# A change to a kernel

A Trainium2 kernel in Tile for eight cores. Each change is traced through the code before it is run; then its result is given, and at the end why.

## The inputs

From the reference program:

~~~python
D_MODEL = 2048
BATCH = 1
SEQ = 256
DEPTH = 2
GRID_W = 64
CTX_LEN = 256
HEAD_DIM = 128
NA_HEADS = 8
NA_WIDTH = NA_HEADS * HEAD_DIM
NA_KH_MAX = 8
NA_KW = 16
S5_WIDTH = 1024
S5_GROUP = 16
S5_GROUPS = S5_WIDTH // S5_GROUP
S5_STATE = 64
DT_MIN = 1e-3
DT_MAX = 1e-1
GQA_HEADS = 16
GQA_KV_HEADS = 4
GQA_WIDTH = GQA_HEADS * HEAD_DIM
GQA_KV_WIDTH = GQA_KV_HEADS * HEAD_DIM
ROPE_THETA = 10000.0
Q_BLOCK = 128
EVEN_IN = 4 * NA_WIDTH + 2 * S5_WIDTH
EVEN_OUT = NA_WIDTH + S5_WIDTH
ODD_IN = 2 * GQA_WIDTH + 2 * GQA_KV_WIDTH
DN_ALPHA = (2 * DEPTH) ** 0.25
DN_BETA = (8 * DEPTH) ** -0.25
LN_EPS = 1e-6
RMS_EPS = 1e-6
kernel_name = "hybrid_natten_s5_gqa_flow_backbone"
~~~

## The kernel

This version passes the check below. Parts that the changes do not touch are left out, as marked.

~~~python
import math
import numpy as np
import concourse.bass as bass
import concourse.tile as tile
from concourse import mybir
BF = mybir.dt.bfloat16
F16 = mybir.dt.float16
F32 = mybir.dt.float32
F32R = mybir.dt.float32r
ALU = mybir.AluOpType
ACT = mybir.ActivationFunctionType
AX = mybir.AxisListType
ALLC = ("core_a", "core_b", "hbm")
GROUPS = [list(range(8))]
MAGIC = 12582912.0
ALPHA = 4.0 ** 0.25
ZS = 2.0 ** -8
MS = 2.0 ** -6
def input_shard_spec():
    return {
        "ev_w_out": (None, None, ALLC),
        "od_w_out": (None, None, ALLC),
        "s5_glu_w": (None, None, ALLC),
        "s5_glu_b": (None, ALLC),
        "s5_d": (None, ALLC),
        "na_rpb": (None, ALLC, None, None),
        "s5_a_re": (None, None, ALLC, None),
        "s5_a_im": (None, None, ALLC, None),
        "s5_log_dt": (None, None, ALLC),
# ... lines 30 to 34 left out
def _consts():
    w = np.arange(64)
    cs = np.clip(w - 8, 0, 48)
    m = (w[None] >= cs[:, None]) & (w[None] < cs[:, None] + 16)
    mask = np.where(m, 0.0, -1e30).astype(np.float32)
    mask = np.concatenate([mask[::-1], mask[::-1]], 0).copy()
# ... lines 41 to 52 left out
    rope = rope.reshape(2, 128, 2, 128).transpose(1, 0, 2, 3).copy()
# ... lines 54 to 70 left out
    big[:, 345:409] = mask
    big[0:4, 409:539] = sel
    big[1, 539:667] = big[3, 539:667] = 1.0
    import ml_dtypes
    identb = np.eye(128).astype(ml_dtypes.bfloat16)
    return dict(big=big, rope=rope, identb=identb)
def kernel(tc, ins, outs):
# ... lines 78 to 83 stand in the diff
    def dma3(out, in_):
        return nc.gpsimd.dma_start(out=out, in_=in_)
    def dma2(out, in_):
        return nc.scalar.dma_start(out=out, in_=in_)
    ENG = mybir.EngineType
    with tc.sbuf_pool(name="sb", bufs=1) as P, tc.psum_pool(name="ps", bufs=1) as PP, tc.manual_schedule(engines={ENG.PE, ENG.DVE, ENG.Activation, ENG.Pool, ENG.SP}):
        def pt(dt=BF):
            return PP.tile([128, 1024 if dt != F32 else 512], dt, name="pt", tag="pt", bufs=2)
        def pa():
            return PP.tile([128, 512], F32, name="pa", tag="pa", bufs=3)
        def pay():
            return PP.tile([128, 512], F32, name="pay", tag="pay", bufs=1)
# ... lines 96 to 98 left out
        def sm(shape, dt=F32, tg=None):
            _n[0] += 1
            nm = "sm" + str(_n[0])
            return P.tile(shape, dt, name=nm, tag=tg or nm)
        def tt(eng, o, a, b, op):
            eng.tensor_tensor(out=o, in0=a, in1=b, op=op)
        def hold(tile_ap, dep_ap):
            V.tensor_copy(tile_ap, dep_ap)
        xs = P.tile([128, 4, 256], BF, name="xs", tag="xs")
        dma(xs[:, 0:2, :], ins["ctx"][0].rearrange("(t p) n -> p t n", p=128)[:, :, bass.ds(pid * 256, 256)])
        dma(xs[:, 2:4, :], ins["x"][0].rearrange("(t p) n -> p t n", p=128)[:, :, bass.ds(pid * 256, 256)])
        identb = P.tile([128, 128], BF, name="identb")
        dident = nc.inline_tensor(C["identb"])
        dma2(identb[:], dident[:])
        cc = P.tile([128, 2, 16], BF, name="cc")
# ... lines 114 to 119 left out
        s5a = P.tile([8, 3, 128], BF, name="s5a")
        dma3(s5a[:, 0, :], ins["s5_a_re"].rearrange("o d (G h) p -> (o d G) (h p)", h=2))
        dma3(s5a[:, 1, :], ins["s5_a_im"].rearrange("o d (G h) p -> (o d G) (h p)", h=2))
        s5l = P.tile([8, 2], BF, name="s5l")
        dma3(s5l[:], ins["s5_log_dt"].rearrange("o d (G h) -> (o d G) h", h=2))
        s5c = P.tile([128, 2, 2, 64], BF, name="s5c")
        s5b = P.tile([128, 2, 8, 16], BF, name="s5b")
        adab = P.tile([1, 2, 3, 256], BF, name="adab")
        def load_ada(l, s, dep=None):
            t_ = P.tile([128, 16, 256], BF, name="aw", tag="ada", bufs=2)
            if dep is not None:
                hold(t_[0:1, 0, 0:1], dep)
            dma(t_[:], ins["ada_w"][l].rearrange("(p k) n -> p k n", p=128)[:, :, bass.ds(pid * 256 + s * 2048, 256)])
# ... lines 133 to 135 left out
        dma(adab[:], ins["ada_b"].rearrange("l (s n) -> l s n", s=3)[:, :, bass.ds(pid * 256, 256)].unsqueeze(0))
        secs = dict(q=0, k=1, v=2, ga=3, u=4, gb=5)
        wkq = P.tile([128, 2, 16, 128], BF, name="wkq", tag="W8a")
        wuv = P.tile([128, 2, 16, 128], BF, name="wuv", tag="W8b")
        wgg = P.tile([128, 2, 16, 128], BF, name="wgg", tag="W8c")
        wsec = dict(k=wkq[:, 0], q=wkq[:, 1], u=wuv[:, 0], v=wuv[:, 1], gb=wgg[:, 0], ga=wgg[:, 1])
        def load_w(s, dep=None):
            if dep is not None:
                hold(wsec[s][0:1, 0, 0:1], dep)
            dma(wsec[s], ins["ev_w_in"][0].rearrange("(k p) n -> p k n", p=128)[:, :, bass.ds(pid * 128 + 1024 * secs[s], 128)])
        load_w("u")
        s5d = P.tile([128, 1], BF, name="s5d")
        glub = P.tile([128, 1], BF, name="glub")
        lnr = P.tile([4, 2, 128], BF, name="lnr")
        warm = sm([1, 1])
        onesb = P.tile([128, 1], BF, name="onesb")
# ... lines 152 to 154 left out
        one4 = P.tile([1, 4], BF, name="one4")
        V.memset(one4[:], 0.0)
        V.memset(one4[:, 0:2], 1.0)
        nhalf = P.tile([128, 16], F32, name="nhalf")
        V.memset(nhalf[:], -0.5)
        ones1 = P.tile([1, 128], F32, name="ones1")
        V.memset(ones1[:], 1.0)
        S.activation(warm[:], ones1[0:1, 0:1], ACT.Exp)
        identh = P.tile([128, 128], F16, name="identh")
        V.tensor_copy(identh[:], identb[:])
        def multi(outs_, n):
            return tc.collective(replica_groups=GROUPS, shared_outs=outs_, sems=n)
        def send(cx, i, out_ap, in_ap):
            inc = cx.remote_dma_broadcast_einops(out_ap, in_ap, remote_sem=cx.sems[i], repeat="R p f -> S p R f")
            return (cx.sems[i], inc, out_ap)
        def recv(cx, h):
            cx.wait_inc(h[0], h[1], acquire=[h[2]])
        xall = P.tile([128, 8, 2, 512], BF, name="xall", tag="C16")
        m0g = P.tile([128, 8, 4], F32, name="m0g")
        m0h = P.tile([128, 8, 4], F32, name="m0h")
        xown = P.tile([128, 2, 512], BF, name="xown")
# ... lines 176 to 181 left out
        def ada_cols(l, s, w_, out):
# ... lines 183 to 188 left out
            return lambda: V.tensor_reduce(out=out, in_=ps[:, 0:8].rearrange("p (m h v) -> p m v h", m=2, h=2), axis=AX.X, op=ALU.add)
        def frac(eng, x, shape, tg=None):
            r_ = sm(shape, tg=tg)
            eng.tensor_scalar(out=r_[:], in0=x, scalar1=MAGIC, scalar2=MAGIC, op0=ALU.add, op1=ALU.subtract)
            tt(eng, x, x, r_[:], ALU.subtract)
        TP = 2 * math.pi * (1 - 2e-7)
        with multi([xall[:], m0g[:], m0h[:]], 3) as cx:
            V.tensor_copy(s5a[:, 2, :].rearrange("p (h q) -> p h q", h=2), s5l[:].unsqueeze(2).to_broadcast([8, 2, 64]))
            ptp = pt()
# ... lines 198 to 202 left out
            pxs = pt()
# ... lines 204 to 209 left out
            S.activation(th4[:], cc[:], ACT.Tanh, scale=0.5)
            V.tensor_copy(xown[:, 0, :], pxs[:, 0:512])
            S.copy(xown[:, 1, :], pxs[:, 512:1024])
            hx = send(cx, 0, xall[:].rearrange("p R m f -> p R (m f)"), xown[:].rearrange("p m f -> p (m f)"))
            V.tensor_scalar(out=th4[:], in0=th4[:], scalar1=0.5, scalar2=0.5, op0=ALU.mult, op1=ALU.add)
# ... lines 215 to 218 left out
            V.tensor_tensor(out=sv[:, 1], in0=sil[:], in1=sv[:, 0], op=ALU.subtract)
# ... lines 220 to 224 left out
            tt(V, mgk[:], elr[:].unsqueeze(2).to_broadcast([128, 8, 9]), kk[:, 0:9].unsqueeze(1).to_broadcast([128, 8, 9]), ALU.mult)
# ... lines 226 to 228 left out
            tt(V, ph[:], th[:].unsqueeze(2).to_broadcast([128, 8, 9]), kk[:, 0:9].unsqueeze(1).to_broadcast([128, 8, 9]), ALU.mult)
# ... lines 230 to 232 left out
            S.activation(sk[:], ph[:], ACT.Sin, scale=TP)
            S.activation(ck[:], ph[:], ACT.Sin, scale=TP / 2)
# ... lines 235 to 238 left out
            tt(V, den[:], den[:], t1[:], ALU.add)
# ... lines 240 to 242 left out
            hm = send(cx, 1, m0g[:], mc0[:, 0].rearrange("p b c -> p (b c)"))
            for i in range(2):
                hold(s5b[0:1, i, 0, 0:1], mc0[0:1, 0, 0, 0:1])
            for i, nm in enumerate(("s5_b_re", "s5_b_im")):
                dma(s5b[:, i], ins[nm].rearrange("o d (G h) p c -> (h p) (o d G) c", h=2))
# ... lines 248 to 253 left out
            for i, nm in enumerate(("ln_g", "ln_b")):
                dma(lnr[2 * i:2 * i + 2, 0, :], ins[nm][0, bass.ds(pid * 256, 256)].rearrange("(m p) -> m p", m=2))
# ... lines 256 to 259 left out
            V.tensor_scalar(out=ck[:], in0=ck[:], scalar1=-2.0, scalar2=1.0, op0=ALU.mult, op1=ALU.add)
# ... lines 261 to 266 left out
            def bcX(L, hf):
                l_ = L[:, 0:4, 7::-1] if hf == 0 else L[:, 4:8, 0:8]
                return l_.unsqueeze(3).to_broadcast([128, 4, 8, 16])
            def bcL(L, hf, n0, n1):
                return L[:, 4 * hf:4 * hf + 4, n0:n1].unsqueeze(3).to_broadcast([128, 4, n1 - n0, 16])
            def bcB(b, hf, n):
                return b[:, 4 * hf:4 * hf + 4, :].unsqueeze(2).to_broadcast([128, 4, n, 16])
            CLr = P.tile([128, 8, 9, 16], F16, name="CLr", tag="CLr")
            CLi = P.tile([128, 8, 9, 16], F16, name="CLi")
            def cl_half(hf):
                hs = slice(4 * hf, 4 * hf + 4)
                tC = sm([128, 4, 9, 16], tg="T4")[:]
                tD = sm([128, 4, 9, 16], tg="T5")[:]
                return [
                    lambda: tt(G, tC, bcL(Lre, hf, 0, 9), bcB(cre, hf, 9), ALU.mult),
                    lambda: tt(G, tD, bcL(Lim, hf, 0, 9), bcB(cim, hf, 9), ALU.mult),
                    lambda: tt(G, CLr[:, hs], tC, tD, ALU.subtract),
                    lambda: tt(G, tC, bcL(nLim, hf, 0, 9), bcB(cre, hf, 9), ALU.mult),
                    lambda: tt(G, tD, bcL(Lre, hf, 0, 9), bcB(cim, hf, 9), ALU.mult),
                    lambda: tt(G, CLi[:, hs], tC, tD, ALU.subtract),
# ... lines 287 to 292 left out
            V.tensor_scalar(out=nre[:], in0=l1r, scalar1=-1.0, scalar2=None, op0=ALU.add)
            tt(V, t1[:], nre[:], are, ALU.mult)
            tt(V, t2[:], l1i, aim, ALU.mult)
            tt(V, fre[:], t1[:], t2[:], ALU.add)
# ... lines 297 to 299 left out
            tt(V, fim[:], t1[:], t2[:], ALU.subtract)
            tt(V, fim[:], fim[:], den[:], ALU.mult)
            def cmul(eng, orr, oi, ar, ai, br, bi, shape):
# ... lines 303 to 305 left out
                tt(eng, orr, orr, m_[:], ALU.subtract)
# ... lines 307 to 309 left out
                tt(eng, oi, oi, m2[:], ALU.add)
            bl = P.tile([128, 2, 8, 2, 16], F16, name="bl", tag="bl")
            G.memset(bl[:], 0.0)
            bre = sm([128, 8, 16])
            bim = sm([128, 8, 16])
            fr_b = fre[:].unsqueeze(2).to_broadcast([128, 8, 16])
            fi_b = fim[:].unsqueeze(2).to_broadcast([128, 8, 16])
            cmul(G, bre[:], bim[:], fr_b, fi_b, s5b[:, 0], s5b[:, 1], [128, 8, 16])
# ... lines 318 to 320 left out
            def x_half(hf, eng=V):
                hs = slice(4 * hf, 4 * hf + 4)
                a_ = sm([128, 4, 8, 16], tg=("T2", "T4")[hf])[:]
# ... lines 324 to 372 left out
            for i in range(2):
                for d_ in range(2):
                    o_ = 256 * i + 128 * d_
# ... lines 376 to 414 left out
        def sec_bias(s, mul=1.0, act=False):
# ... lines 416 to 428 left out
        uT = P.tile([128, 512], F32, name="uT", tag="uT")
        u16 = P.tile([128, 512], F16, name="u16", tag="u16")
# ... lines 431 to 464 left out
        def gate_fin(s, pg, bb, th_, scale):
            o_ = th_
# ... lines 467 to 470 left out
            return o_
        Bc = P.tile([128, 2, 8, 128], F16, name="Bc", tag="Bc")
        def bc_half(hf):
            ptx = pt(F16)
            for ri, X in enumerate((Xre, Xim)):
                for dG in range(4 * hf, 4 * hf + 4):
                    o_ = 512 * ri + 128 * (dG % 4)
                    T.transpose(ptx[:, o_:o_ + 128], X[:, dG].rearrange("p a b -> p (a b)"), identh[:])
            (S.copy if hf == 1 else V.tensor_copy)(Bc[:, :, 4 * hf:4 * hf + 4, :].rearrange("p r a b -> p r (a b)"), ptx[:].rearrange("p (r f) -> p r f", r=2))
        U1 = P.tile([64, 8, 8, 16], F16, name="U1", tag="CLb")
        p1 = pt(F16)
        uv = u16[:].rearrange("p (j t) -> p t j", t=8)
        for t_ in range(8):
            T.transpose(p1[0:64, 128 * t_:128 * t_ + 128], uv[:, t_, :], identh[:])
# ... lines 485 to 491 left out
        U2 = P.tile([128, 8, 64], F16, name="U2", tag="U2")
        U2r = P.tile([128, 8, 64], F16, name="U2r", tag="U2r")
        p2 = pt(F16)
        for g in range(8):
            T.transpose(p2[:, 64 * g:64 * g + 64], U1[:, g].rearrange("j t c -> j (t c)"), identh[0:64, 0:64])
        V.tensor_copy(U2[:].rearrange("p a b -> p (a b)"), p2[:, 0:512])
        S.copy(U2r[:].rearrange("p g (s j) -> p g s j", s=2), p2[:, 0:512].rearrange("p (g s j) -> p g s j", g=8, s=2)[:, :, :, ::-1])
# ... lines 499 to 503 left out
        def cast_w(s, kq):
            wr = P.tile([128, 8, 128], F32R, name="wr", tag="wr", bufs=2)
            (G.tensor_copy if s == "k" else S.copy)(wr[:], wsec[s][:, 8 * kq:8 * kq + 8, :])
# ... lines 507 to 511 left out
        pga = pay()
        gate_mm("ga", pga, 0, 5)
        V.scalar_tensor_tensor(out=cSr[:], in0=cSr[:], scalar=-2.0, in1=cSr[:], op0=ALU.mult, op1=ALU.mult)
        V.tensor_scalar_add(rot[:, 1, :], cSr[:].rearrange("p a b -> p (a b)"), 1.0)
        rho = sm([128, 8, 64], tg="rho")
# ... lines 517 to 521 left out
        for ri, b_ in enumerate((bre, bim)):
            for h in range(2):
                S.copy(bl[64 * h:64 * h + 64, ri, :, h, :], b_[64 * h:64 * h + 64])
        vps = [pa(), pa()]
        for ri in range(2):
            for dG in range(8):
                for h in range(2):
                    g = 2 * (dG % 4) + h
                    T.matmul(vps[ri][64 * h:64 * h + 64, 64 * dG:64 * dG + 64], lhsT=Bc[:, ri, dG, 64 * h:64 * h + 64],
                             rhs=(U2 if dG < 4 else U2r)[:, g, :], start=True, stop=True, tile_position=(0, 64 * h))
        sh3 = [128, 512]
        sSf, cSf = rot[:, 0, :], rot[:, 1, :]
        vr = sm(sh3, tg="T0")
        vi_ = sm(sh3, tg="T1")
        m1 = sm(sh3, tg="T2")
        m2 = sm(sh3, tg="T3")
        tt(V, vr[:], vps[0][:], cSf, ALU.mult)
        tt(V, m1[:], vps[1][:], sSf, ALU.mult)
        tt(V, vr[:], vr[:], m1[:], ALU.add)
        tt(V, vi_[:], vps[1][:], cSf, ALU.mult)
        tt(V, m2[:], vps[0][:], sSf, ALU.mult)
        tt(V, vi_[:], vi_[:], m2[:], ALU.subtract)
        rhf = rho[:].rearrange("p a b -> p (a b)")
        vt = P.tile([128, 4, 128], F16, name="vt", tag="vt")
        pvt = pt(F16)
        for t_ in range(4):
            T.transpose(pvt[:, 128 * t_:128 * t_ + 128], vT[:, 128 * t_:128 * t_ + 128], identh[:])
        V.tensor_copy(vt[:].rearrange("p a b -> p (a b)"), pvt[:, 0:512])
# ... lines 550 to 553 left out
        V.tensor_tensor_scan(out=sr[:], data0=rhf, data1=vr[:], initial=0.0, op0=ALU.mult, op1=ALU.add)
        V.tensor_tensor_scan(out=si[:], data0=rhf, data1=vi_[:], initial=0.0, op0=ALU.mult, op1=ALU.add)
        Sre = P.tile([128, 8, 66], F16, name="Sre")
        Sim = P.tile([128, 8, 66], F16, name="Sim")
        G.memset(Sre[:, :, 1:2], 0.0)
        G.memset(Sim[:, :, 1:2], 0.0)
        n1 = sm(sh3, F16, tg="T0")
        n2 = sm(sh3, F16, tg="T2")
        n3 = sm(sh3, F16, tg="T1")
        n4 = sm(sh3, F16, tg="T3")
# ... lines 564 to 566 left out
        tt(V, Sre[:, :, 2:66], v3(n1), v3(n2), ALU.subtract)
        tt(V, n3[:], sr[:], sSf, ALU.mult)
        tt(V, n4[:], si[:], cSf, ALU.mult)
        tt(V, Sim[:, :, 2:66], v3(n3), v3(n4), ALU.add)
# ... lines 571 to 575 left out
        def proj_kq(s):
            pp = pa()
# ... lines 578 to 580 left out
        def taps_mm(d_):
            pk = pt(F32)
# ... lines 583 to 588 left out
            for g in range(8):
                o_ = taps[:, d_, :, g, :]
                i_ = pk[:, 0:128].rearrange("p (k c) -> p k c", c=16)
                if d_ == 0:
                    S.mul(o_, i_, gm[:, g:g + 1])
                else:
                    V.tensor_scalar_mul(o_, i_, gm[:, g:g + 1])
# ... lines 596 to 606 left out
        graw = P.tile([128, 512], F32, name="graw", tag="gate_ga")
# ... lines 608 to 610 left out
        pk_ = pa()
# ... lines 612 to 622 left out
        for ri, CL in enumerate((CLr, CLi)):
            G.tensor_copy(CLb[:, ri], CL[:, 4:8, 1:9, :][:, :, ::-1, :])
        bq = sec_bias("q", 128.0 ** -0.5, act=True)
        pq_ = pa()
# ... lines 627 to 630 left out
        flipb = P.tile([128, 128], BF, name="flipb")
        G.tensor_copy(flipb[:], flipf)
        for i in range(2):
            tt(G, bias[i][:], bias[i][:], maskf.unsqueeze(1).to_broadcast([128, 4, 64]), ALU.add)
        for ty in range(2):
            sl = slice(256 * ty, 256 * ty + 256)
            S.activation(qT[:, sl], pq_[:, sl], ACT.Identity, bias=bq[:, 1 - ty:2 - ty], scale=128.0 ** -0.5)
        late = P.tile([128, 4, 16, 256], BF, name="late", tag="A32")
        w_out, wo1, w1b = late[:, 0], late[:, 1], late[:, 2]
# ... lines 640 to 642 left out
        w1a = P.tile([128, 16, 256], BF, name="w1a", tag="W8a")
        w1g = P.tile([128, 16, 256], BF, name="w1g", tag="W8c")
        dma(w1a[:, :, 0:128], odw[:, :, bass.ds(kvp * 128 + 2048, 128)])
        dma(w1a[:, :, 128:256], odw[:, :, bass.ds(kvp * 128 + 2560, 128)])
        dma(w_out, ins["ev_w_out"][0].rearrange("(k p) n -> p k n", p=128))
        na = [dict() for _ in range(4)]
        def na_s(qt):
# ... lines 650 to 653 left out
            ps = pt(F32) if qt == 3 else pa()
# ... lines 655 to 659 left out
            ex = d["ex"] = P.tile([128, 512], F16, name="ex", tag=("T1", "T2", "T4", "xs")[qt])
            sme = d["sme"] = sm([128, 1])
            S.activation(ex[:, 0:w_], ps[:, 0:w_], ACT.Exp, bias=nmx[:], accum_out=sme[:])
# ... lines 663 to 668 left out
        def na_t(qt):
            d = na[qt]
            w_ = d["w"]
            ptt = pt(F16)
            for kt in range(d["nk"]):
                T.transpose(ptt[:, 128 * kt:128 * kt + 128], d["pn"][:, 128 * kt:128 * kt + 128], identh[:])
            pT = d["pT"] = P.tile([128, 512], F16, name="pT", tag="pT", bufs=2)
            S.copy(pT[:, 0:w_], ptt[:, 0:w_])
        def na_o(qt):
            d = na[qt]
            po = psm()
            for kt in range(d["nk"]):
                T.matmul(po[:, 0:128], lhsT=vt[:, kt, :], rhs=d["pT"][:, 128 * kt:128 * kt + 128], start=(kt == 0), stop=(kt == d["nk"] - 1))
            sl = slice(128 * qt, 128 * qt + 128)
            tt(V, m0a[:, sl], po[:, 0:128], sga[:, sl], ALU.mult)
        yps = pay()
        yv = yps[:].rearrange("p (j t) -> p j t", t=8)
        uv2 = u16[:].rearrange("p (j t) -> p j t", t=8)
        def tau_mm(t0, t1):
            for tau in range(t0, t1):
                for d_ in range(2):
                    lt = taps[:, d_, tau].rearrange("p g c -> p (g c)")
                    if tau == 0:
                        T.matmul(yps[:], lhsT=lt, rhs=u16[:], start=(d_ == 0), stop=False)
# ... lines 693 to 697 left out
        for h in range(2):
            py = pa()
# ... lines 700 to 702 left out
                       (Sb[rows, 0, Gi, :], CLb[rows, 0, Gi]), (Sb[rows, 1, Gi, :], CLb[rows, 1, Gi])]
                for i, (l_, r_) in enumerate(ops):
                    T.matmul(py[0:64, 128 * Gi:128 * Gi + 128], lhsT=l_, rhs=r_.rearrange("p k c -> p (k c)"), start=(i == 0), stop=(i == 3), tile_position=(64 * h, 0))
            yd = Ysb[:].rearrange("j t (G h) c -> h j t G c", h=2)[h].rearrange("j t G c -> j G t c")
            (V.tensor_copy if h == 0 else S.copy)(yd, py[0:64, :].rearrange("j (g t c) -> j g t c", g=4, t=8))
        tau_mm(0, 8)
        for t_ in range(8):
            T.matmul(yv[:, :, t_], lhsT=Ysb[:, t_].rearrange("j g c -> j (g c)"), rhs=identh[0:64, 0:64], start=False, stop=(t_ == 7))
        ysb = P.tile([128, 512], F32, name="ysb", tag="T5")
        tt(V, ysb[:], uT[:], yps[:], ALU.add)
        zb = P.tile([128, 512], F32, name="zb", tag="rho")
        zb16 = P.tile([128, 512], F16, name="zb16", tag="zb16")
        S.activation(zb[:], ysb[:], ACT.Gelu_apprx_tanh)
        V.tensor_copy(zb16[:], zb[:])
        zball = P.tile([128, 8, 512], F16, name="zball", tag="W8b")
        m0a = P.tile([128, 512], F16, name="m0a", tag="m0a")
        m0b = P.tile([128, 512], F16, name="m0b", tag="m0b")
        m0all = P.tile([128, 2, 8, 512], F16, name="m0all", tag="C16")
        with multi([zball[:], m0all[:], ABg[:]], 4) as cx:
            hz = send(cx, 0, zball[:], zb16[:])
            for qt in range(4):
                na_s(qt)
            hold(w1b[0:1, 0, 0:1], zb16[0:1, 0:1])
            dma(w1b, odw[:, :, bass.ds(pid * 256, 256)])
# ... lines 727 to 731 left out
            tga = P.tile([128, 512], F32, name="tga", tag="T3")
            S.activation(tga[:], graw[:], ACT.Tanh, scale=0.5)
            V.tensor_scalar(out=tga[:], in0=tga[:], scalar1=0.5 * ZS, scalar2=0.5 * ZS, op0=ALU.mult, op1=ALU.add)
            sga = graw
            tt(V, sga[:], tga[:], graw[:], ALU.mult)
            pgb = pa()
# ... lines 738 to 746 left out
            na_n(3)
            na_o(1)
            gate_mm("gb", pgb, 10, 13)
            na_t(3)
            na_o(2)
            gate_mm("gb", pgb, 13, 16)
            na_o(3)
            ha = send(cx, 1, m0all[:, 0], m0a[:])
            tgb = gate_act("gb", pgb, bgb)
            sgb = gate_fin("gb", pgb, bgb, tgb, ZS)
            recv(cx, hz)
            pg = pa()
            for r in range(8):
                T.matmul(pg[:], lhsT=glu_w[:, r, :], rhs=zball[:, r, :], start=(r == 0), stop=(r == 7))
            r1 = ada_cols(1, 1, aw_sc1, sc1[:])
            plr = pt()
            T.transpose(plr[:, 0:4], lnr[:, 0, :], identb[0:4, 0:4])
            glubh = sm([128, 1])
            V.tensor_scalar_mul(glubh[:], glub[:], 0.5)
            zg = sm([128, 512], tg="T5")
            tt(V, zg[:], zb[:], sgb[:], ALU.mult)
            sg = sm([128, 512], tg="T4")
            S.activation(sg[:], pg[:], ACT.Tanh, scale=0.5, bias=glubh[:])
            V.tensor_scalar(out=sg[:], in0=sg[:], scalar1=0.5, scalar2=0.5, op0=ALU.mult, op1=ALU.add)
            tt(V, m0b[:], zg[:], sg[:], ALU.mult)
            hb = send(cx, 2, m0all[:, 1], m0b[:])
            r2 = ada_cols(1, 0, aw_sh1, sh1[:])
            S.mul(axT[:, 0].rearrange("p a b -> p (a b)"), xown[:].rearrange("p a b -> p (a b)"), ALPHA * ZS)
            V.tensor_copy(lnc[:].rearrange("p a b -> p (a b)"), plr[:, 0:4])
            r1()
            V.tensor_scalar_add(sc1[:], sc1[:], 1.0)
            for ab in range(2):
                tt(V, AB[:, ab], sc1[:], lnc[:, ab, :].unsqueeze(2).to_broadcast([128, 2, 2]), ALU.mult)
            gtA = sm([128, 2, 2])
            r2()
            tt(V, AB[:, 1], AB[:, 1], sh1[:], ALU.add)
            hab = send(cx, 3, ABg[:], AB[:].rearrange("p a m v -> p (a m v)"))
            lnbc = P.tile([128, 4, 256], BF, name="lnbc", tag="qT")
            qkg = P.tile([128, 2, 128], BF, name="qkg")
# ... lines 786 to 792 left out
            for l in range(2):
                dma(lnbc[:, 2 * l, :], ins["ln_g"][l:l + 1, bass.ds(pid * 256, 256)].to_broadcast([128, 256]))
                dma(lnbc[:, 2 * l + 1, :], ins["ln_b"][l:l + 1, bass.ds(pid * 256, 256)].to_broadcast([128, 256]))
            tt(G, gtA[:], gt0[:], AB[:, 0], ALU.mult)
            for mt in range(2):
                for ty in range(2):
                    sl = slice(256 * ty, 256 * ty + 256)
                    S.mul(axT[:, 1, mt, sl], axT[:, 0, mt, sl], AB[:, 0, mt, 1 - ty:2 - ty])
            recv(cx, ha)
            z16 = P.tile([128, 2, 512], F16, name="z16", tag="z16")
            za = P.tile([128, 2, 512], F16, name="za", tag="CLb")
            zsq = P.tile([128, 2, 512], BF, name="zsq", tag="Xre")
            pys = [pa(), pa()]
# ... lines 806 to 808 left out
            recv(cx, hb)
            recv(cx, hab)
        zall = P.tile([128, 2, 8, 512], F16, name="zall", tag="B16")
        st0g = P.tile([128, 8, 8], F32, name="st0g")
        st0 = P.tile([128, 8], F32, name="st0")
        cs = P.tile([8, 768], F32R, name="cs", tag="CLr")
        ab16 = P.tile([128, 16, 8], F16, name="ab16")
        rp_t = P.tile([128, 2, 2, 3, 128], F16, name="rp_t", tag="taps")
        rv = rope[:].rearrange("p (t c d) -> p t c d", t=2, c=2)
        def rope_tab(t_):
            for hd, gi in ((0, 1), (1, 0), (2, 0)):
                tt(G, rp_t[:, t_, 0, hd, :], rv[:, t_, 0, :], qkf[:, gi, :], ALU.mult)
                tt(G, rp_t[:, t_, 1, hd, 0:64], rv[:, t_, 1, 0:64], qkf[:, gi, 64:128], ALU.mult)
                tt(G, rp_t[:, t_, 1, hd, 64:128], rv[:, t_, 1, 64:128], qkf[:, gi, 0:64], ALU.mult)
        def ln_stats(stg, nt, eps):
            tot = sm([128, nt, 2])
            V.tensor_reduce(out=tot[:].rearrange("p a b -> p (a b)"), in_=stg.rearrange("p R f -> p f R"), axis=AX.X, op=ALU.add)
# ... lines 826 to 830 left out
            V.scalar_tensor_tensor(out=ve[:], in0=tot[:, :, 1], scalar=1.0 / 2048, in1=m2_[:], op0=ALU.mult, op1=ALU.subtract)
            V.tensor_scalar(out=ve[:], in0=ve[:], scalar1=0.0, scalar2=eps, op0=ALU.max, op1=ALU.add)
            rs = sm([128, nt])
            tt(G, rs[:], ve[:], nhalf[:, 0:nt], ALU.pow)
            return mu, rs, ve
        zk = lambda k, t_: zall[:, k % 2, k // 2, 128 * t_:128 * t_ + 128]
        korder = [2 * r for r in range(8)] + [2 * r + 1 for r in range(8)]
        with multi([zall[:], st0g[:]], 3) as cx:
            abv = ab16[:].rearrange("p (R m) (v a h) -> p h R m v a", m=2, v=2, a=2)
            abg = ABg[:].rearrange("p R (a m v) -> p R m v a", a=2, m=2)
            for m in range(2):
                for v_ in range(2):
                    V.tensor_copy(abv[:, 0, :, m, v_], abg[:, :, m, v_])
                    tt(V, abv[:, 1, :, m, v_], abg[:, :, m, v_], abv[:, 0, :, m, v_], ALU.subtract)
            hzs = []
            for mt in range(2):
                for k in range(8, 16):
                    T.matmul(pys[mt][:], lhsT=w_out[:, k, 128 * mt:128 * mt + 128], rhs=m0all[:, 1, k - 8, :], start=False, stop=(k == 15))
                for dst, sc_, i in ((za, gtA, 1), (z16, gt0, 0)):
                    for ty in range(2):
                        sl = slice(256 * ty, 256 * ty + 256)
                        V.scalar_tensor_tensor(out=dst[:, mt, sl], in0=pys[mt][:, sl], scalar=sc_[:, mt, 1 - ty:2 - ty], in1=axT[:, i, mt, sl], op0=ALU.mult, op1=ALU.add)
                hzs.append(send(cx, mt, zall[:, mt], za[:, mt, :]))
                S.activation(zsq[:, mt, :], z16[:, mt, :], ACT.Square)
            pcs = pt(F32)
            csT = P.tile([128, 48], F32, name="csT")
            def cs_mm(i):
                w_ = (w1a, w1b, w1g)[i // 2]
                for k in range(16):
                    T.matmul(pcs[:, 8 * i:8 * i + 8], lhsT=w_[:, k, 128 * (i % 2):128 * (i % 2) + 128], rhs=ab16[:, k, :], start=(k == 0), stop=(k == 15))
            for i in range(4):
                cs_mm(i)
            gt1 = P.tile([128, 2, 2], F32, name="gt1")
            r3 = ada_cols(1, 2, aw_gt1, gt1[:])
            V.tensor_copy(csT[:, 0:32], pcs[:, 0:32])
            r3()
            qkf = P.tile([128, 2, 128], F32, name="qkf", tag="bl")
            V.tensor_scalar_mul(qkf[:, 0, :], qkg[:, 0, :], 128.0 ** -0.5)
            V.tensor_copy(qkf[:, 1, :], qkg[:, 1, :])
# ... lines 870 to 875 left out
            hs = send(cx, 2, st0g[:], st0[:])
            hold(w1g[0:1, 0, 0:1], st0[0:1, 0:1])
            dma(w1g[:], odw[:, :, bass.ds(pid * 256 + 3072, 256)])
            dma(wo1, ins["od_w_out"][0].rearrange("(k p) n -> p k n", p=128))
            pct = pt(F32)
            for i in range(4):
                T.transpose(pct[0:8, 128 * i:128 * i + 128], csT[:, 8 * i:8 * i + 8], identf)
            S.copy(cs[:, 0:512], pct[0:8, :])
            pgt = pt(F32)
            for m in range(2):
                T.matmul(pgt[:, 128 * m:128 * m + 128], lhsT=gt1[:, m, 0:1].to_broadcast([128, 128]), rhs=identf, start=True, stop=True)
            gtb = P.tile([128, 256], F32, name="gtb")
# ... lines 888 to 913 stand in the diff
        rope_tab(1)
        lrow = sm([128, 4, 8])
        V.memset(lrow[:], 0.0)
        sg0 = sm([128, 4])
        tt(V, sg0[:], ve0[:], rs0[:], ALU.mult)
        for ty, o in ((0, 4), (1, 0)):
            ts_ = slice(2 * ty, 2 * ty + 2)
            V.tensor_scalar_mul(lrow[:, ts_, o:o + 2], mu0[:, ts_].unsqueeze(2).to_broadcast([128, 2, 2]), -1.0)
            V.tensor_copy(lrow[:, ts_, o + 2:o + 4], sg0[:, ts_].unsqueeze(2).to_broadcast([128, 2, 2]))
        ga_ = sm([128, 256], tg="T1")
        ba_ = sm([128, 256], tg="T2")
# ... lines 925 to 1025 stand in the diff
            dgs = P.tile([128, 4, 128], F16, name="dgs", tag="T5")
            def at_s(i):
                x_, hd = i // 2, i % 2
                ps = pay() if i == 3 else pa()
                T.matmul(ps[:], lhsT=qT1[:, 256 * x_ + 128 * hd:256 * x_ + 128 * hd + 128], rhs=kT1[:], start=True, stop=True)
                nmx = sm([128, 1])
                V.tensor_reduce(out=nmx[:], in_=ps[:], axis=AX.X, op=ALU.max, negate=True)
                pe = P.tile([128, 512], F16, name="pe", tag="pe" if i < 2 else "pn", bufs=2)
                sme = sm([128, 1])
                at[i] = [pe, sme, ps, nmx]
            def at_e(i):
                pe, sme, ps, nmx = at[i]
                S.activation(pe[:], ps[:], ACT.Exp, bias=nmx[:], accum_out=sme[:])
            def at_n(i):
                ri = sm([128, 1])
                V.reciprocal(ri[:], at[i][1][:])
                V.tensor_scalar_mul(dgs[:, i, :], identh[:], ri[:])
            def at_t(i):
                pe = at[i][0]
                ptt = pt(F32)
# ... lines 1046 to 1048 left out
                S.copy(pT[:], ptt[:])
                at[i].append(pT)
            def at_o(i):
                x_, hd = i // 2, i % 2
                po = pa()
                for kt in range(4):
                    T.matmul(po[:, 0:128], lhsT=v1[:, kt, :], rhs=at[i][4][:, 128 * kt:128 * kt + 128], start=(kt == 0), stop=(kt == 3))
                tt(V, m1T[:, x_, hd, :], po[:, 0:128], sg1[:, hd, 128 * x_:128 * x_ + 128], ALU.mult)
                h1s.append(send(cx, i, m1all[:, x_, hd], m1T[:, x_, hd, :]))
            def warm_pe(n):
# ... lines 1059 to 1109 stand in the diff
            fin = P.tile([128, 2, 256], BF, name="fin", tag="cT")
            def z_tile(t_):
                py = pa()
                for hd in range(2):
                    recv(cx, h1s[2 * t_ + hd])
                    for r in range(8):
                        T.matmul(py[:, 0:256], lhsT=m1all[:, t_, hd, r, :], rhs=wo1[:, 2 * r + hd, :], start=(hd == 0 and r == 0), stop=(hd == 1 and r == 7))
                yg = sm([128, 256], tg="T0")
                tt(V, yg[:], py[:, 0:256], gtb[:], ALU.mult)
                V.scalar_tensor_tensor(out=z1[:, t_, :], in0=yg[:], scalar=1.0, in1=x1a[:, t_, :], op0=ALU.mult, op1=ALU.add, accum_out=st1[:, 2 * t_:2 * t_ + 1])
                junk2 = sm([128, 256], tg="T1")
                S.activation(junk2[:], z1[:, t_, :], ACT.Square, accum_out=st1[:, 2 * t_ + 1:2 * t_ + 2])
                return send(cx, 4 + t_, st1g[t_][:], st1[:, 2 * t_:2 * t_ + 2])
            def f_tile(t_):
                tot = sm([128, 2])
                V.tensor_reduce(out=tot[:], in_=st1g[t_][:].rearrange("p R f -> p f R"), axis=AX.X, op=ALU.add)
                m2_ = sm([128, 1])
                eps = 1e-6 * 2048.0 * 2048.0
                V.tensor_scalar(out=m2_[:], in0=tot[:, 0:1], scalar1=tot[:, 0:1], scalar2=eps, op0=ALU.mult, op1=ALU.subtract)
                rs1 = sm([128, 1])
                V.scalar_tensor_tensor(out=rs1[:], in0=tot[:, 1:2], scalar=2048.0, in1=m2_[:], op0=ALU.mult, op1=ALU.subtract)
                V.tensor_scalar(out=rs1[:], in0=rs1[:], scalar1=eps, scalar2=None, op0=ALU.max)
                tt(G, rs1[:], rs1[:], nhalf[:, 0:1], ALU.pow)
                mu1 = sm([128, 1])
                V.tensor_scalar_mul(mu1[:], tot[:, 0:1], 1.0 / 2048)
                f_ = sm([128, 256], tg="T2")
                V.scalar_tensor_tensor(out=f_[:], in0=z1[:, t_, :], scalar=mu1[:, 0:1], in1=lnbc[:, 2, :], op0=ALU.subtract, op1=ALU.mult)
                V.scalar_tensor_tensor(out=fin[:, t_, :], in0=f_[:], scalar=rs1[:, 0:1], in1=lnbc[:, 3, :], op0=ALU.mult, op1=ALU.add)
                return send(cx, 6 + t_, fall[:, t_], fin[:, t_, :])
            hst0 = z_tile(0)
            hst1 = z_tile(1)
            recv(cx, hst0)
            hf0 = f_tile(0)
            recv(cx, hst1)
            hf1 = f_tile(1)
            recv(cx, hf0)
            dma(outs[0][0, 0:128, :].rearrange("p (R c) -> p R c", R=8), fall[:, 0])
            recv(cx, hf1)
        dma(outs[0][0, 128:256, :].rearrange("p (R c) -> p R c", R=8), fall[:, 1])
~~~

## The check

Each version is built for the chip and then run in the instruction-level simulator with its race detector on. The run must end, and the outputs must be finite and agree with the reference within bounds. A version can fail by a data race, a semaphore race, a deadlock, NaN or inf, wrong values, a read of memory that it has not written, or a refusal by the build. The simulator fills memory that was never written with NaN and refuses most reads of bytes that still belong to an earlier tile. Tile gives a tile its slot at its first write; tiles of one tag take their slots in the order in which the code first writes them, while other ready work may be reordered; a deadlock over slots is found when the kernel is built.

## Change 1, to the kernel above

~~~diff
--- before.py
+++ after.py
@@ -78,6 +78,8 @@
     nc = tc.nc
     C = _consts()
     pid = nc.sync.partition_id()
+    pid_t = nc.tensor.partition_id()
+    pid_v = nc.vector.partition_id()
     V, S, G, T = nc.vector, nc.scalar, nc.gpsimd, nc.tensor
     def dma(out, in_):
         return nc.sync.dma_start(out=out, in_=in_)
@@ -888,26 +890,29 @@
             S.mul(gtb[:], pgt[:, 0:256], 1.0 / MS)
             recv(cx, hzs[0])
             rope_tab(0)
-            pX = [pa(), pa()]
-            pC = [pa(), pay()]
+            pKV = pa()
+            pQ = [pa(), pa()]
             pG = [psm(), psm()]
-            def mmX(x_, half):
+            par_t = (pid_t % 2) * 128
+            par_v = pid_v % 2
+            def mmKV(half):
                 for k in korder[8 * half:8 * half + 8]:
-                    T.matmul(pX[x_][:, 0:256], lhsT=zk(k, 2 + x_), rhs=w1a[:, k, :], start=(k == 0), stop=False)
-                    T.matmul(pX[x_][:, 256:512], lhsT=zk(k, 2 + x_), rhs=w1b[:, k, :], start=False, stop=False)
-            def lwX(x_):
-                T.matmul(pX[x_][:], lhsT=lw[:, 256 + 128 * x_:384 + 128 * x_], rhs=cs[:, 0:512], start=False, stop=True)
-            def mmC(c_, half):
+                    for y in (1, 0):
+                        T.matmul(pKV[:, 256 * y:256 * y + 256], lhsT=zall[:, k % 2, k // 2, bass.ds(par_t + 256 * y, 128)], rhs=w1a[:, k, :], start=(k == 0 and y == 1), stop=False)
+            def lwKV():
+                for y in (1, 0):
+                    T.matmul(pKV[:, 256 * y:256 * y + 256], lhsT=lwo[:, y, :], rhs=cs[:, 0:256], start=False, stop=(y == 0))
+            def mmQ(x_, half):
                 for k in korder[8 * half:8 * half + 8]:
-                    T.matmul(pC[c_][:, 0:256], lhsT=zk(k, c_), rhs=w1a[:, k, :], start=(k == 0), stop=False)
-                if half:
-                    T.matmul(pC[c_][:, 0:256], lhsT=lw[:, 128 * c_:128 * c_ + 128], rhs=cs[:, 0:256], start=False, stop=True)
+                    T.matmul(pQ[x_][:, 0:256], lhsT=zk(k, 2 + x_), rhs=w1b[:, k, :], start=(k == 0), stop=False)
+            def lwQ(x_):
+                T.matmul(pQ[x_][:, 0:256], lhsT=lw[:, 256 + 128 * x_:384 + 128 * x_], rhs=cs[:, 256:512], start=False, stop=True)
             def mmG(hd, half):
                 for k in korder[8 * half:8 * half + 8]:
                     T.matmul(pG[hd][:, 0:256], lhsT=w1g[:, k, 128 * hd:128 * hd + 128], rhs=zall[:, k % 2, k // 2, 256:512], start=(k == 0), stop=False)
                 if half:
                     T.matmul(pG[hd][:, 0:256], lhsT=cs[:, 512 + 128 * hd:640 + 128 * hd], rhs=lw[:, 256:512], start=False, stop=True)
-            mmX(0, 0)
+            mmKV(0)
             recv(cx, hzs[1])
             recv(cx, hs)
         mu0, rs0, ve0 = ln_stats(st0g[:, :, 0:8], 4, 1e-6 * ZS * ZS)
@@ -925,101 +930,137 @@
         V.tensor_scalar_mul(ga_[:], lnbc[:, 0, :], ALPHA)
         V.tensor_scalar_mul(ba_[:], lnbc[:, 1, :], ALPHA)
         x1a = P.tile([128, 2, 256], F32, name="x1a", tag="Xim")
-        mmX(0, 1)
+        mmKV(1)
         plw = pt(F32)
         for t_ in range(4):
             T.transpose(plw[0:8, 128 * t_:128 * t_ + 128], lrow[:, t_, :], identf)
         lw = P.tile([8, 512], F32R, name="lw", tag="lw")
+        lwo = P.tile([8, 2, 128], F32R, name="lwo")
+        V.tensor_copy(lwo[:].unsqueeze(1), plw[0:8, :].rearrange("p (y t c) -> p t y c", y=2, t=2)[:, bass.ds(par_v, 1)])
         V.tensor_copy(lw[:], plw[0:8, :])
         plr2 = pt(F32)
         for t_ in range(2):
             T.transpose(plr2[0:1, 128 * t_:128 * t_ + 128], rs0[:, 2 + t_:3 + t_], identf)
         rsrow = P.tile([1, 256], F32, name="rsrow", tag="rsrow")
         S.copy(rsrow[:], plr2[0:1, 0:256])
-        mmX(1, 0)
-        lwX(0)
+        mmQ(0, 0)
+        lwKV()
         px1 = pt(F16)
         for t_ in range(2):
             for mt in range(2):
                 T.transpose(px1[:, 256 * t_ + 128 * mt:256 * t_ + 128 * mt + 128], z16[:, mt, 256 + 128 * t_:384 + 128 * t_], identh[:])
+        mmQ(0, 1)
+        lwQ(0)
+        pcs = pt(F32)
+        cs_mm(4)
+        cs_mm(5)
         epv = sm([128, 4])
         V.tensor_scalar_mul(epv[:], ve0[:], 1e-6)
-        mmX(1, 1)
-        lwX(1)
+        mmQ(1, 0)
+        epo = sm([128, 2])
+        rso = sm([128, 2])
+        V.tensor_copy(epo[:].unsqueeze(1), epv[:].rearrange("p (y t) -> p t y", t=2)[:, bass.ds(par_v, 1), :])
+        V.tensor_copy(rso[:].unsqueeze(1), rs0[:].rearrange("p (y t) -> p t y", t=2)[:, bass.ds(par_v, 1), :])
         kn = P.tile([128, 4, 128], F16, name="kn", tag="m0b")
         qn = P.tile([128, 2, 2, 128], F16, name="qn", tag="m0a")
         v1 = P.tile([128, 4, 128], F16, name="v1")
+        kvm = P.tile([128, 2, 2, 128], F16, name="kvm")
+        kvall = P.tile([128, 8, 512], F16, name="kvall", tag="C16")
         junk = sm([128, 128], tg="T5")
-        def rms(t_, pA, nh):
-            msq = sm([128, 3])
-            for hd in range(nh):
-                o_ = 0 if hd == 0 else 128 + 128 * hd
-                S.activation(junk[:], pA[:, o_:o_ + 128], ACT.Square, accum_out=msq[:, hd:hd + 1])
-            cn = sm([128, 3])
-            V.tensor_scalar(out=cn[:, 0:nh], in0=msq[:, 0:nh], scalar1=1.0 / 128, scalar2=epv[:, t_:t_ + 1], op0=ALU.mult, op1=ALU.add)
-            tt(G, cn[:, 0:nh], cn[:, 0:nh], nhalf[:, 0:nh], ALU.pow)
-            return cn
-        def rope_x(x_, cn):
-            t_ = 2 + x_
-            raw = sm([128, 3, 128], tg=("T0", "T3")[x_])
-            for hd in range(3):
-                o_ = 0 if hd == 0 else 128 + 128 * hd
-                S.mul(raw[:, hd, :], pX[x_][:, o_:o_ + 128], cn[:, hd:hd + 1])
-            a1 = sm([128, 3, 128], tg="T1")
-            a2 = sm([128, 3, 128], tg="T2")
-            tt(V, a1[:], raw[:], rp_t[:, x_, 0], ALU.mult)
-            tt(V, a2[:].rearrange("p h (s d) -> p h s d", s=2), raw[:].rearrange("p h (s d) -> p h s d", s=2)[:, :, ::-1, :],
-               rp_t[:, x_, 1].rearrange("p h (s d) -> p h s d", s=2), ALU.mult)
-            return a1, a2
-        def rope_y(x_, a1, a2):
-            tt(V, kn[:, 2 + x_, :], a1[:, 0, :], a2[:, 0, :], ALU.add)
-            tt(V, qn[:, x_], a1[:, 1:3, :], a2[:, 1:3, :], ALU.add)
-        def knc(c_, cn):
-            V.scalar_tensor_tensor(out=kn[:, c_, :], in0=pC[c_][:, 0:128], scalar=cn[:, 0:1], in1=qkf[:, 1, :], op0=ALU.mult, op1=ALU.mult)
-        cx0 = rms(2, pX[0], 3)
-        for t_ in range(2):
+        def x1_tile(t_):
             V.scalar_tensor_tensor(out=x1a[:, t_, :], in0=px1[:, 256 * t_:256 * t_ + 256], scalar=mu0[:, 2 + t_:3 + t_], in1=ga_[:], op0=ALU.subtract, op1=ALU.mult)
             V.scalar_tensor_tensor(out=x1a[:, t_, :], in0=x1a[:, t_, :], scalar=rs0[:, 2 + t_:3 + t_], in1=ba_[:], op0=ALU.mult, op1=ALU.add)
-        ra = rope_x(0, cx0)
-        cx1 = rms(3, pX[1], 3)
-        rope_y(0, *ra)
-        mmC(0, 0)
-        mmC(0, 1)
-        mmC(1, 0)
-        mmC(1, 1)
-        pcs = pt(F32)
-        cs_mm(4)
-        cs_mm(5)
-        rb = rope_x(1, cx1)
-        cc0 = rms(0, pC[0], 1)
-        rope_y(1, *rb)
+        msk = sm([128, 2])
+        for y in (1, 0):
+            S.activation(junk[:], pKV[:, 256 * y:256 * y + 128], ACT.Square, accum_out=msk[:, y:y + 1])
+        cnk = sm([128, 2])
+        V.scalar_tensor_tensor(out=cnk[:], in0=msk[:], scalar=1.0 / 128, in1=epo[:], op0=ALU.mult, op1=ALU.add)
+        tt(G, cnk[:], cnk[:], nhalf[:, 0:2], ALU.pow)
+        x1_tile(0)
+        for y in (1, 0):
+            S.mul(kvm[:, y, 1, :], pKV[:, 256 * y + 128:256 * y + 256], rso[:, y:y + 1])
+        rawk = sm([128, 128], tg="T3")
+        S.mul(rawk[:], pKV[:, 256:384], cnk[:, 1:2])
+        V.scalar_tensor_tensor(out=kvm[:, 0, 0, :], in0=pKV[:, 0:128], scalar=cnk[:, 0:1], in1=qkf[:, 1, :], op0=ALU.mult, op1=ALU.mult)
+        k1 = sm([128, 128], tg="T0")
+        k2 = sm([128, 128], tg="gate_ga")
+        tt(V, k1[:].unsqueeze(1), rawk[:].unsqueeze(1), rp_t[:, bass.ds(par_v, 1), 0, 0, :], ALU.mult)
+        tt(V, k2[:].rearrange("p (s d) -> p s d", s=2), rawk[:].rearrange("p (s d) -> p s d", s=2)[:, ::-1, :],
+           rp_t[:, bass.ds(par_v, 1), 1, 0, :].rearrange("p o (s d) -> p (o s) d", s=2), ALU.mult)
+        tt(V, kvm[:, 1, 0, :], k1[:], k2[:], ALU.add)
         V.tensor_copy(csT[:, 32:48], pcs[:, 32:48])
-        cc1 = rms(1, pC[1], 1)
-        mmG(0, 0)
         pct = pt(F32)
         for i in range(2):
             T.transpose(pct[0:8, 128 * i:128 * i + 128], csT[:, 32 + 8 * i:40 + 8 * i], identf)
-        S.copy(cs[:, 512:768], pct[0:8, 0:256])
-        knc(0, cc0)
-        knc(1, cc1)
-        kT1 = P.tile([128, 512], F16, name="kT1", tag="vt")
-        qT1 = P.tile([128, 512], F16, name="qT1", tag="u16")
+        mmQ(1, 1)
+        lwQ(1)
+        with multi([kvall[:]], 1) as cx:
+            hkv = send(cx, 0, kvall[:], kvm[:].rearrange("p y w d -> p (y w d)"))
+            def rms(x_):
+                msq = sm([128, 2])
+                for hd in range(2):
+                    S.activation(junk[:], pQ[x_][:, 128 * hd:128 * hd + 128], ACT.Square, accum_out=msq[:, hd:hd + 1])
+                cn = sm([128, 2])
+                V.tensor_scalar(out=cn[:], in0=msq[:], scalar1=1.0 / 128, scalar2=epv[:, 2 + x_:3 + x_], op0=ALU.mult, op1=ALU.add)
+                tt(G, cn[:], cn[:], nhalf[:, 0:2], ALU.pow)
+                return cn
+            def rope_q(x_, cn):
+                raw = sm([128, 2, 128], tg=("T0", "T3")[x_])
+                for hd in range(2):
+                    S.mul(raw[:, hd, :], pQ[x_][:, 128 * hd:128 * hd + 128], cn[:, hd:hd + 1])
+                a1 = sm([128, 2, 128], tg="T1")
+                a2 = sm([128, 2, 128], tg="T2")
+                tt(V, a1[:], raw[:], rp_t[:, x_, 0, 1:3], ALU.mult)
+                tt(V, a2[:].rearrange("p h (s d) -> p h s d", s=2), raw[:].rearrange("p h (s d) -> p h s d", s=2)[:, :, ::-1, :],
+                   rp_t[:, x_, 1, 1:3].rearrange("p h (s d) -> p h s d", s=2), ALU.mult)
+                tt(V, qn[:, x_], a1[:], a2[:], ALU.add)
+            cq0 = rms(0)
+            S.copy(cs[:, 512:768], pct[0:8, 0:256])
+            x1_tile(1)
+            rope_q(0, cq0)
+            cq1 = rms(1)
+            rope_q(1, cq1)
+            mmG(0, 0)
+            mmG(1, 0)
+            kT1 = P.tile([128, 512], F16, name="kT1", tag="vt")
+            qT1 = P.tile([128, 512], F16, name="qT1", tag="u16")
+            mmG(0, 1)
+            prb = pt(F32)
+            T.matmul(prb[:, 0:256], lhsT=ones1[:], rhs=rsrow[:], start=True, stop=True)
+            rsbc = P.tile([128, 256], F32, name="rsbc", tag="U2")
+            S.copy(rsbc[:], prb[:, 0:256])
+            pqt = pt(F16)
+            for x_ in range(2):
+                for hd in range(2):
+                    o_ = 256 * x_ + 128 * hd
+                    T.transpose(pqt[:, o_:o_ + 128], qn[:, x_, hd, :], identh[:])
+            S.copy(qT1[:], pqt[:, 0:512])
+            recv(cx, hkv)
+        kvp_v = kvall[:].rearrange("p (g j) (y w d) -> p g (j y) w d", j=2, y=2, w=2)
+        pair = pid_v // 2
+        V.tensor_copy(kn[:].unsqueeze(1), kvp_v[:, bass.ds(pair, 1), :, 0, :])
+        V.tensor_copy(v1[:].unsqueeze(1), kvp_v[:, bass.ds(pair, 1), :, 1, :])
+        sg1 = P.tile([128, 2, 256], F32, name="sg1", tag="uT")
+        def sg_a(hd):
+            gs = sm([128, 256], tg=("gate_ga", "T0")[hd])
+            V.scalar_tensor_tensor(out=gs[:], in0=pG[hd][:, 0:256], scalar=0.5 * MS, in1=rsbc[:], op0=ALU.mult, op1=ALU.mult)
+            return gs
+        def sg_t(hd, gs):
+            tg = sm([128, 256], tg=("gate_gb", "T4")[hd])
+            S.activation(tg[:], gs[:], ACT.Tanh, scale=1.0 / MS)
+            return gs, tg
+        def sg_b(hd, gs, tg):
+            V.scalar_tensor_tensor(out=sg1[:, hd, :], in0=tg[:], scalar=1.0, in1=gs[:], op0=ALU.add, op1=ALU.mult)
+        q0 = sg_a(0)
+        g0 = sg_t(0, q0)
         pkt = pt(F16)
-        pqt = pt(F16)
-        for x_ in range(2):
-            for hd in range(2):
-                o_ = 256 * x_ + 128 * hd
-                T.transpose(pqt[:, o_:o_ + 128], qn[:, x_, hd, :], identh[:])
-        S.copy(qT1[:], pqt[:, 0:512])
-        for t_ in (2, 3, 0, 1):
+        for t_ in range(4):
             T.transpose(pkt[:, 128 * t_:128 * t_ + 128], kn[:, t_, :], identh[:])
         V.tensor_copy(kT1[:], pkt[:, 0:512])
-        for t_, pA in ((2, pX[0]), (3, pX[1]), (0, pC[0]), (1, pC[1])):
-            S.mul(v1[:, t_, :], pA[:, 128:256], rs0[:, t_:t_ + 1])
         m1T = P.tile([128, 2, 2, 128], F16, name="m1T", tag="zb16")
         m1all = P.tile([128, 2, 2, 8, 128], F16, name="m1all", tag="B16")
         st1g = [P.tile([128, 8, 2], F32, name=f"st1g{i}") for i in range(2)]
-        fall = P.tile([128, 2, 8, 256], BF, name="fall", tag="C16")
+        fall = P.tile([128, 2, 8, 256], BF, name="fall", tag="W8b")
         with multi([m1all[:], st1g[0][:], st1g[1][:], fall[:]], 8) as cx:
             h1s = []
             at = {}
@@ -1059,51 +1100,32 @@
                 pd = psm()
                 for _ in range(n):
                     T.matmul(pd[:, 0:256], lhsT=wo1[:, 0, 0:128], rhs=wo1[:, 0, :], start=True, stop=True)
-            sg1 = P.tile([128, 2, 256], F32, name="sg1", tag="uT")
-            def sg_a(hd):
-                gs = sm([128, 256], tg=("gate_ga", "T0")[hd])
-                V.scalar_tensor_tensor(out=gs[:], in0=pG[hd][:, 0:256], scalar=0.5 * MS, in1=rsbc[:], op0=ALU.mult, op1=ALU.mult)
-                return gs
-            def sg_t(hd, gs):
-                tg = sm([128, 256], tg=("gate_gb", "T4")[hd])
-                S.activation(tg[:], gs[:], ACT.Tanh, scale=1.0 / MS)
-                return gs, tg
-            def sg_b(hd, gs, tg):
-                V.scalar_tensor_tensor(out=sg1[:, hd, :], in0=tg[:], scalar=1.0, in1=gs[:], op0=ALU.add, op1=ALU.mult)
             at_s(0)
             at_e(0)
             at_s(1)
             at_e(1)
-            prb = pt(F32)
-            T.matmul(prb[:, 0:256], lhsT=ones1[:], rhs=rsrow[:], start=True, stop=True)
-            rsbc = P.tile([128, 256], F32, name="rsbc", tag="U2")
-            S.copy(rsbc[:], prb[:, 0:256])
-            mmG(0, 1)
             at_n(0)
             at_s(2)
+            mmG(1, 1)
             at_t(0)
             at_e(2)
-            mmG(1, 0)
             at_n(1)
-            at_n(2)
             at_s(3)
             at_t(1)
             at_e(3)
-            mmG(1, 1)
-            q0 = sg_a(0)
             q1 = sg_a(1)
-            g0 = sg_t(0, q0)
-            at_n(3)
+            at_n(2)
             sg_b(0, *g0)
             at_o(0)
+            g1 = sg_t(1, q1)
             at_t(2)
-            g1 = sg_t(1, q1)
+            at_n(3)
             sg_b(1, *g1)
             at_o(1)
             at_t(3)
             at_o(2)
             at_o(3)
-            warm_pe(8)
+            warm_pe(6)
             V.tensor_scalar_mul(lnbc[:, 2, :], lnbc[:, 2, :], 2048.0)
             z1 = P.tile([128, 2, 256], F32, name="z1", tag="Xre")
             st1 = P.tile([128, 4], F32, name="st1")
~~~

### Trace

1. Hunks in order.
 - Registers `pid_t` and `pid_v` appear on the tensor and vector engines.
 - `pX`/`pC` become `pKV` (one bank, two token tiles) and `pQ`. `mmKV` picks its stationary columns with a register. Each core now projects K/V for only half the tokens.
 - New `lwo`, `epo`, `rso`, `kvm` and `kvall` (tag `C16`); a new collective with one semaphore exchanges K/V.
 - `kn`/`v1` are copied out of `kvall` at `pair`; `kT1` is transposed in order 0..3; `fall` moves from `C16` to `W8b`.
 - The gate helpers move ahead of the attention collective; `mmG`, `at_n` and `sg_*` are reordered; `warm_pe` runs 6 times.

2. Does `pKV` accumulate properly with two column groups in one bank? The first trip is k=0, y=1: `start=(k == 0 and y == 1)` is true, so the whole bank's bits are cleared on all quadrants and columns 256:512 are written. With k=0, y=0, start is false and the bits of columns 0:256 are clear, so they are overwritten. At k=2 both add. The last trip of `mmKV(1)` is k=15, also adding. `lwKV` adds y=1, then y=0 with stop. Columns 256:512 never see a stop flag, but the Trainium skill's PSUM page says the last flag behaves as 0x0. The sums are right.

3. Which tokens does a core take? Columns 0:256 of `zall` are context and 256:512 are x. `bass.ds(par_t + 256 * y, 128)` on an odd core gives 128:256 for y=0 and 384:512 for y=1, that is tiles 1 and 3, or 2y+par. The range ends at 512 at most. The correction rows come from `plw` viewed as `p (y t c) -> p t y c` at t=par, again tile 2y+par. `epo` and `rso` use `(y t)` with t=2, hence column 2y+par. All three agree. Shapes: `lwo[:].unsqueeze(1)` is [8,1,2,128], as is the source.

4. Are the first-half reads ordered after arrival? `mmKV(0)` uses k=0,2,..,14, so `k % 2` is 0 and the bytes lie in `zall[:, 0]`, received by `recv(cx, hzs[0])` just above. `mmKV(1)` follows `recv(cx, hzs[1])`. The register moves only the last dimension, so no byte of `zall[:, 1]` is touched early.

5. K/V arithmetic. `msk[:, y]` squares columns 256y:256y+128; `cnk = msk/128 + epo`, then the power on Pool, as the removed `rms` did. Context K is `pKV[:, 0:128]` times `cnk[:, 0:1]` times `qkf[:, 1, :]`, matching `knc`. For x, `rawk` is scaled by `cnk[:, 1:2]`, then multiplied by `rp_t[:, par, 0, 0]` and, halves reversed, by `rp_t[:, par, 1, 0]`; head 0 holds the K norm weights. `rp_t` is full after `rope_tab(0)` and `rope_tab(1)`. The pattern `p o (s d) -> p (o s) d` merges a dimension of size 1. V is scaled by `rso`. Each vector instruction has at most one PSUM tensor.

6. Does the gathered order break attention? `kvall` row R holds (y w d). In `p (g j) (y w d) -> p g (j y) w d`, j steps 512 elements and y steps 256, so (j y) is one run of four steps of 256. For core 5, pair is 2: rows 4 and 5, giving tiles context 0, x 0, context 1, x 1. This differs from the old order 0,1,2,3. But `kn` and `v1` share the permutation, `kT1` is filled with t in 0..3, and `at_o` pairs `v1[:, kt]` with columns 128*kt. The printed score path has no mask, so the sum over keys is unchanged. The choice of pair needs `kvp` to be pid//2; its definition is left out, though sixteen query heads, four KV heads and two query heads per core give that value.

7. Q path. `mmQ` accumulates `w1b` into columns 0:256 and closes with `cs[:, 256:512]`, which are the `w1b` sums from `cs_mm(2)` and `cs_mm(3)`. `rope_q` uses heads `1:3` of `rp_t`, the two Q copies. The epsilon column is 2+x_. Correct.

8. Could the two `pt` slots deadlock? First writes run `plw`, `plr2`, `px1`, `pcs`, `pct`, `prb`, `pqt`, `pkt`. In the strictest case `pct` needs `px1` free, and `px1` is last read by `x1_tile(1)` on Vector, written later. Before it Vector needs `csT` from `pcs` (matmuls precede `pct` on the tensor queue) and the `msq` squares of `pQ[0]`, whose `lwQ(0)` precedes `pct`. Scalar runs those squares before `S.copy(cs[:, 512:768], pct...)`. Nothing there waits on `pct` or `mmQ(1,1)`, so no cycle. `prb` then follows `pcs`, `pqt` follows `pct`, and `pkt` follows `prb`, each drained by an earlier line.

9. `pa` slots: `pKV`, `pQ[0]` and `pQ[1]` take the three. `at_s(0..2)` reuse them after `kvm` and both `rope_q` calls; `at_s(3)` takes `pay`. `at_o(0..2)` follow `at_e(0..2)`, and `at_o(3)` follows the multiply of `at_o(0)`. It drains. `psm` is left out, but `pG` is still two tiles and `warm_pe` comes after `sg_a(0)`.

10. SBUF tags. `ga_`/`ba_` hold T1/T2 until `x1_tile(1)`; `rope_q(0)` writes a1/a2 afterwards on the same engine. `rawk` (T3), `k1` (T0) and `k2` (`gate_ga`) are all consumed by the `kvm[:, 1, 0, :]` add before `raw` and `gs` come. `dgs` (T5) follows `junk`. `pT` rotates as the at_t/at_o order permits: 0, 1, o0, 2, o1, 3. `kvall` is 8 KiB in a 16 KiB slot, `fall` is 8 KiB in an 8 KiB slot, and untagged growth is about 2 KiB (`lwo`, `kvm`).

11. Are remote writes safe over old tenants? `kvall` follows `m0all`, whose last reads are the k 8..15 matmuls. `fall` follows `zball`, read by the glu matmuls, on the printed lines. `m1all` shares `B16` with `zall`, still read by `mmG(1, 1)` inside the last collective. Every `at_o` matmul comes after that matmul on the tensor queue, and nothing that `mmG(1, 1)` waits for needs `m1all`, so waiting for the slot closes no loop. The Trainium skill does not say how a collective signals that a buffer is ready.

12. New collective. It is opened after the earlier one closed. `kvm` is fully written before `send`; `recv(cx, hkv)` precedes both copies out of `kvall`, and all eight rows are sent. The kvm chain uses only earlier Pool work, so the later `rms` power behind the send makes no cycle.

13. Gate and attention order. `rsbc` is written by Scalar before `sg_a(0)`. `mmG(0,1)` follows the `cs[:, 512:768]` copy. `sg_a(1)` waits on `mmG(1,1)`, which depends on nothing later in Vector. Every `at_t(i)` comes after `at_n(i)`, which comes after `at_e(i)`; `sg_b(0)` and `sg_b(1)` precede `at_o(0)`/`at_o(1)`, with both written before `at_o(2)`.

14. Weighing: no printed line shows a fault. The riskiest new access is the register-indexed read of `kvall`, closed by `recv(cx, hkv)`. Remaining doubt lies in builder handling of register-held stationary operands and in left-out users of `W8b`. The forecast is a pass.

Verdict before the run: it passes the check (chance of passing: 77 in 100).

### Result

The version passed the check.

## Why change 1 passed

A near version deadlocked:

~~~text
concourse.bass_interp.DeadlockException: Deadlock detected!
Tile sm96_1710 (needed by I-1712, InstTensorTensor from kernel.py::108) is waiting for a slot of tag 'T1' of pool 'sb' (bufs=1); all of that tag's slots are held by sm82_1554.
If the tiles on a line above must be live at the same time, raise bufs= for their tag or give some of them another tag.
Core 0, ins I-1713, InstTensorTensor from kernel.py::108 deadlocked waiting for instruction I-1712, InstTensorTensor from kernel.py::108 to start in instruction I-1713
Core 0, ins I-1714, InstTensorTensor from kernel.py::108 deadlocked waiting for instruction I-1713, InstTensorTensor from kernel.py::108 to complete in instruction I-1714
[cut]
~~~

From that version to this one (the hunks that bear on the fault; 4 others are left out):

~~~diff
--- before.py
+++ after.py
@@ -951,4 +946,8 @@
         mmQ(0, 0)
         lwKV()
+        px1 = pt(F16)
+        for t_ in range(2):
+            for mt in range(2):
+                T.transpose(px1[:, 256 * t_ + 128 * mt:256 * t_ + 128 * mt + 128], z16[:, mt, 256 + 128 * t_:384 + 128 * t_], identh[:])
         mmQ(0, 1)
         lwQ(0)
@@ -956,8 +955,4 @@
         cs_mm(4)
         cs_mm(5)
-        px1 = pt(F16)
-        for t_ in range(2):
-            for mt in range(2):
-                T.transpose(px1[:, 256 * t_ + 128 * mt:256 * t_ + 128 * mt + 128], z16[:, mt, 256 + 128 * t_:384 + 128 * t_], identh[:])
         epv = sm([128, 4])
         V.tensor_scalar_mul(epv[:], ve0[:], 1e-6)
@@ -973,4 +968,7 @@
         kvall = P.tile([128, 8, 512], F16, name="kvall", tag="C16")
         junk = sm([128, 128], tg="T5")
+        def x1_tile(t_):
+            V.scalar_tensor_tensor(out=x1a[:, t_, :], in0=px1[:, 256 * t_:256 * t_ + 256], scalar=mu0[:, 2 + t_:3 + t_], in1=ga_[:], op0=ALU.subtract, op1=ALU.mult)
+            V.scalar_tensor_tensor(out=x1a[:, t_, :], in0=x1a[:, t_, :], scalar=rs0[:, 2 + t_:3 + t_], in1=ba_[:], op0=ALU.mult, op1=ALU.add)
         msk = sm([128, 2])
         for y in (1, 0):
@@ -979,4 +977,5 @@
         V.scalar_tensor_tensor(out=cnk[:], in0=msk[:], scalar=1.0 / 128, in1=epo[:], op0=ALU.mult, op1=ALU.add)
         tt(G, cnk[:], cnk[:], nhalf[:, 0:2], ALU.pow)
+        x1_tile(0)
         for y in (1, 0):
             S.mul(kvm[:, y, 1, :], pKV[:, 256 * y + 128:256 * y + 256], rso[:, y:y + 1])
@@ -1016,10 +1015,7 @@
                    rp_t[:, x_, 1, 1:3].rearrange("p h (s d) -> p h s d", s=2), ALU.mult)
                 tt(V, qn[:, x_], a1[:], a2[:], ALU.add)
-            def x1_tile(t_):
-                V.scalar_tensor_tensor(out=x1a[:, t_, :], in0=px1[:, 256 * t_:256 * t_ + 256], scalar=mu0[:, 2 + t_:3 + t_], in1=ga_[:], op0=ALU.subtract, op1=ALU.mult)
-                V.scalar_tensor_tensor(out=x1a[:, t_, :], in0=x1a[:, t_, :], scalar=rs0[:, 2 + t_:3 + t_], in1=ba_[:], op0=ALU.mult, op1=ALU.add)
             cq0 = rms(0)
             S.copy(cs[:, 512:768], pct[0:8, 0:256])
-            x1_tile(0)
+            x1_tile(1)
             rope_q(0, cq0)
             cq1 = rms(1)
@@ -1130,8 +1126,5 @@
             at_o(2)
             at_o(3)
-            x1_tile(1)
             warm_pe(6)
-            pass
-            pass
             V.tensor_scalar_mul(lnbc[:, 2, :], lnbc[:, 2, :], 2048.0)
             z1 = P.tile([128, 2, 256], F32, name="z1", tag="Xre")
~~~

The weak point was the tail of `ga_`/`ba_`, which hold tags T1 and T2 (one slot each) until `x1_tile(1)` has read them. `rope_q` then writes `a1` (T1) and `a2` (T2). In the passing version `x1_tile(1)` stands just before `rope_q(0, cq0)`, so both readers precede the new tenants on the Vector queue, and the slots come free.

In the near version `x1_tile(0)` stood there, while `x1_tile(1)` came after `at_o(3)`. `rope_q(0, cq0)` therefore had to write T1 before its holder's last reader, which sits later on the same Vector queue. The message says so: a tensor-tensor waits "for a slot of tag 'T1'", "all of that tag's slots are held by sm82_1554", and later tensor-tensor instructions wait on it. The message does not name the tiles `a1` and `ga_`, but `sm` numbers its tiles in call order, and in the printed lines `a1` of `rope_q(0, cq0)` is the fourteenth `sm` call after `ga_`, as 96 is after 82.

The other moves go with this one and do not free T1 by themselves. `px1` is transposed before `mmQ(0, 1)`, and `x1_tile(0)` moves up beside the K/V work. With the late `x1_tile(1)`, `px1` would also have kept its `pt` slot through attention; no message reports that.

The rule, which fits the message and what the check says of Tile: a tile takes its slot at its first write, and a slot is freed only after its tenant's last access.

The trace in hindsight. Step 10 decided it: `ga_`/`ba_` "hold T1/T2 until `x1_tile(1)`", with `rope_q(0)` writing afterwards. Step 8 covered the matching `px1` slot. Step 11's "`m1all` shares `B16` with `zall`" and its order on the tensor queue hold on the printed lines. Step 6 rested on the left-out definition of `kvp`, step 9 on the left-out `psm`, and step 2's stop-flag claim on the PSUM page. The pass settles in the simulator the doubts about register-held stationary operands and the `W8b` tenants; it settles nothing about the chip.

To carry over. When work is reordered around single-buffer tags, check that each old tenant's last reader stands before the next tenant's first write on the in-order queue that runs both, including readers hidden in a helper called later.
